# A change to a kernel

A Trainium2 kernel in raw Bass. Each change is traced through the code before it is run; then its result is given, and at the end why.

## The inputs

From the reference program:

~~~python
D_MODEL = 1024
BATCH = 1
SEQ = 256
DEPTH = 2
DEC_BATCH = 8
DEC_SEQ = 8
PAST_LEN = 2048
PAGE_SIZE = 128
PLE_DIM = 256
W_POOL = 512
POOL_WINDOWS = (2, 4, 8, 16)
N_POOL_GROUPS = 4
POOL_GROUP = W_POOL // N_POOL_GROUPS
POOL_BUF = max(POOL_WINDOWS) - 1
W_SCONV = 512
SCONV_K = 3
W_CCONV = 512
CCONV_K = 31
D_FF = 2816
N_BRANCH = 3
IN_COLS = W_POOL + 3 * W_SCONV + 2 * W_CCONV + N_BRANCH * D_MODEL
EPS = 1e-6
kernel_name = "hybrid_pool_shortconv_conformer_decoder_step"
~~~

The reference program's inputs, by name, type and shape:

~~~text
x_prompt: float32 [1, 256, 1024]
x_sample: float32 [8, 8, 1024]
p_prompt: float32 [2, 1, 256, 256]
p_sample: float32 [2, 8, 8, 256]
state_pool: float32 [2, 8, 15, 512]
state_sconv: float32 [2, 8, 2, 512]
state_cconv: float32 [2, 8, 30, 512]
g_f1_pre: float32 [2, 1024]
w_f1_gate: float32 [2, 1024, 2816]
w_f1_up: float32 [2, 1024, 2816]
w_f1_down: float32 [2, 2816, 1024]
g_f1_post: float32 [2, 1024]
g_mix_pre: float32 [2, 1024]
w_in: float32 [2, 1024, 6144]
pool_w: float32 [2, 4, 128, 128]
pool_scale: float32 [2, 512]
w_pool_out: float32 [2, 512, 1024]
sc_conv: float32 [2, 3, 512]
w_sc_out: float32 [2, 512, 1024]
cf_conv: float32 [2, 31, 512]
cf_conv_b: float32 [2, 512]
cf_ln_g: float32 [2, 512]
cf_ln_b: float32 [2, 512]
w_cf_out: float32 [2, 512, 1024]
w_o: float32 [2, 1024, 1024]
g_mix_post: float32 [2, 1024]
g_f2_pre: float32 [2, 1024]
w_f2_gate: float32 [2, 1024, 2816]
w_f2_up: float32 [2, 1024, 2816]
w_f2_down: float32 [2, 2816, 1024]
g_f2_post: float32 [2, 1024]
g_ple_pre: float32 [2, 1024]
w_ple_gate: float32 [2, 1024, 1024]
w_ple_proj: float32 [2, 256, 1024]
g_ple_post: float32 [2, 1024]
g_final: float32 [1024]
~~~

## The kernel

This version passes the check below. Parts that the changes do not touch are left out, as marked.

~~~python
from contextlib import ExitStack
import concourse.bass as bass
from concourse import mybir
F32 = mybir.dt.float32
F32R = mybir.dt.float32r
ALU = mybir.AluOpType
ACT = mybir.ActivationFunctionType
P = 128
DEPTH = 2
D = 1024
DFF = 2816
W = 512
PLE = 256
SEQ, NSEQ, SLEN = 256, 8, 8
T = SEQ + NSEQ * SLEN
TPAD = 384
DT, FT, WT, PT = D // P, DFF // P, W // P, PLE // P
EPS = 1e-6
CK, SK, WMAX = 31, 3, 16
CH, SH, AH = CK - 1, SK - 1, WMAX - 1
# ... lines 21 to 57 left out
RING3 = 4
_COLS = [("g_f1_post", DT), ("g_mix_pre", DT), ("g_mix_post", DT), ("g_f2_pre", DT), ("g_f2_post", DT),
         ("g_ple_pre", DT), ("g_ple_post", DT), ("g_next", DT), ("pool_scale", WT), ("cf_conv_b", WT),
         ("cf_ln_g", WT), ("cf_ln_b", WT), ("sc_conv", SK * WT), ("cf_conv", CK * WT)]
COL = {n: sum(k for _, k in _COLS[:i]) for i, (n, _) in enumerate(_COLS)}
NCOL = sum(k for _, k in _COLS)
FIRST_G = DEPTH * NCOL
# ... lines 65 to 68 left out
def trunk(nc, x, par, side, early, w_proj, streams, y, states):
    with ExitStack() as ctx:
        def sb(name, cols, dt=F32, where=ctx):
            return where.enter_context(nc.sbuf_tensor(name, [P, *cols], dt))
        def sem(name):
            return ctx.enter_context(nc.semaphore(name))
# ... lines 75 to 83 left out
        sg = sb("sg", [RING3, T])
        sq = sb("sq", [2, T])
        ssq = sb("ssq", [TPAD])
        rb = sb("rb", [T])
        pars = sb("pars", [NPAR])
        cur = sb("cur", [NCOL])
        ones = sb("ones", [P])
# ... lines 91 to 102 left out
            mid_hi = sb("mid_hi", [FT, T], F32R, ffn)
            mid_lo = sb("mid_lo", [FT, T], F32R, ffn)
        cbuf = sb("cbuf", [WT, padded(CH)])
        sbuf = sb("sbuf", [WT, padded(SH)])
        abuf = sb("abuf", [WT, padded(AH)])
        bg = sb("bg", [WT, T])
        cc = sb("cc", [WT, T])
# ... lines 110 to 116 left out
        ps = ctx.enter_context(nc.psum_tensor("ps", [P, 8, 512], F32))
        STATB = 7
        bc = ps[:, STATB, 64:64 + T]
        FIRST_BANKS = (4, 5, 6, 3)
# ... lines 121 to 137 left out
        squared = sem("squared")
        f_out = sem("f_out")
        summed = sem("summed")
# ... lines 141 to 146 left out
        step_t = sem("step_t")
        h_ready = sem("h_ready")
# ... lines 149 to 194 left out
        def v_moved(L, ph, n):
            return L * NMOVED + MOVED0[ph] + n + 5
        def v_sq(L, name, m):
            return L * NSQ + (m + 1 if name is None else DT + SQ0[name] + m + 1)
# ... lines 199 to 218 left out
        def part(i, buf, hist_rows, tile, at):
            row = buf[:, tile, :]
            return pad_sample(row, hist_rows, at) if i else pad_prompt(row, hist_rows, at)
# ... lines 222 to 228 stand in the diff
            def load_x(c):
                k = slice(c * (DT // 2), (c + 1) * (DT // 2))
                sp.dma_start(h[:, k, :], x.rearrange("p (k t) -> p k t", t=T)[:, k, :]).then_inc((loaded, loaded_rest)[c], 16)
            load_x(0)
            def load_pair(L, ph, pair, layer=None):
                src = streams[ph]
                for s in range(2):
                    sp.wait_ge(w_lo, L * NHALF + 4 * (PAIR0[ph] + pair) + 2 * s + 2)
                    row = ((L if layer is None else layer) * PAIRS[ph] + pair) * 2 + s
                    sp.dma_start(raw[:, 2 * s:2 * s + 2, 0:HALF[ph]],
                                 src[bass.ds(row, 1), :, :].rearrange("a p (h n) -> (a p) h n", h=2)
                                 ).then_inc(raw_in[s], 16)
            load_pair(0, "f1_up", 0)
            load_x(1)
            with sp.Fori(0, DEPTH) as L:
# ... lines 244 to 247 left out
                for ph, n, _ in PHASES:
# ... lines 249 to 252 left out
                    if ph == "f2_dn":
                        sp.wait_ge(moved, v_moved(L, "out2", DT - 1))
                        sp.dma_start(proj_raw, w_proj[bass.ds(L, 1), :, :].rearrange("a p n -> (a p) n")).then_inc(proj_in, 16)
                    if n > 2:
                        with sp.Fori(1 if ph == "f1_up" else 0, n) as i:
# ... lines 258 to 261 left out
                load_pair(L + 1, "f1_up", 0, layer=DEPTH - 1)
        @block.tensor
        def _(pe):
# ... lines 265 to 272 left out
            def pair_of_x(L, ph, pair, moved0, between={}, stat=None, banks_free=False, xl=None):
                for j in range(4):
                    wait_half(L, ph, pair, j)
                    if j < 3 and banks_free:
                        pass
                    else:
                        pe.wait_ge(moved, moved0 + j - 4)
                    for k in range(DT):
                        if xl is not None and j == 0:
                            pe.wait_ge(x_ready, xl + k + 1)
                        mm = products(ps[:, j, 0:T], j, k * P, x_hi[:, k, :], x_lo[:, k, :], k == 0, k == DT - 1)
                    mm.then_inc(halves_done, 1)
                    if j in between:
                        between[j](L, stat)
            def first_pair(L, ph, xl, stat):
                half = DT // 2
                def some(j, ks):
                    for k in ks:
                        mm = products(ps[:, FIRST_BANKS[j], 0:T], j, k * P, x_hi[:, k, :], x_lo[:, k, :], k == 0, k == DT - 1)
                    return mm
                for j in range(3):
                    wait_half(L, ph, 0, j)
                for k in range(half):
                    pe.wait_ge(x_ready, xl + k + 1)
                    for j in range(3):
                        some(j, [k])
                wait_half(L, ph, 0, 3)
                if ph == "pg":
                    pe.wait_ge(proj_act, (L + 1) * (DT - PROJ_DVE))
                some(3, range(half))
                for k in range(half, DT):
                    pe.wait_ge(x_ready, xl + k + 1)
                    for j in range(2):
                        mm = some(j, [k])
# ... lines 307 to 325 stand in the diff
                for t in range(3):
                    n = min(P, T - t * P)
                    mm = pe.matmul(ps[:, STATB, 64 + t * P:64 + t * P + n], rinv[:, t:t + 1].broadcast_to([P, P]),
                                   ident[:, 0:n], start=True, stop=True)
                mm.then_inc(bc_full, 1)
            def down(L, ph, banks_left, which, n):
                with pe.Fori(0, PAIRS[ph]) as i:
                    pe.wait_ge(moved, banks_left)
                    for j in range(4):
                        g, c = j % 2, j // 2
                        wait_half(L, ph, i, j)
                        if c == 0:
                            pe.wait_ge(f_out, v_f(L, n, 2 * i + g - 2))
                        pe.wait_ge(mid_ready, L * 2 * FT + which * FT + 2 + (c + 1) * (FT // 2))
                        for k in range(FT // 2):
                            m = c * (FT // 2) + k
                            mm = products(ps[:, g, 0:T], j, k * P, mid_hi[:, m, :], mid_lo[:, m, :], m == 0, m == FT - 1)
                        mm.then_inc(halves_done, 1)
            def narrow(L, ph, kt, rhs_hi, rhs_lo):
                for j in range(4):
                    wait_half(L, ph, 0, j)
                    for c in range(2):
                        q = 2 * j + c
                        pe.wait_ge(moved, v_moved(L, ph, q) - 4)
                        for k in range(kt):
                            mm = products(ps[:, q % 4, 0:T], j, k * 2 * P + c * P, rhs_hi[:, k, :], rhs_lo[:, k, :],
                                          k == 0, k == kt - 1)
                    mm.then_inc(halves_done, 1)
# ... lines 354 to 360 stand in the diff
                keep_warm(WARM_SUM)
                sums(L, "post1")
# ... lines 363 to 369 stand in the diff
                pe.wait_ge(yb_ready, L * WT + WT)
                narrow(L, "out0", WT, y0_hi, y0_lo)
                pair_of_x(L, "gate1", 0, v_moved(L, "gate1", 0))
                def pool_products(L, _):
                    pe.wait_ge(pw_split, L * 2 + 4)
                    for g in range(WT):
                        pe.wait_ge(pm_ready, L * WT + g + 1)
                        if g == 3:
                            pe.wait_ge(moved, v_moved(L, "gate1", 4))
                        out = ps[:, POOLW_BANKS[g], 0:T]
# ... lines 380 to 383 left out
                pair_of_x(L, "gate1", 1, v_moved(L, "gate1", 4), {1: pool_products})
                pe.wait_ge(moved, v_moved(L, "poolw", WT - 1))
# ... lines 386 to 388 left out
                pair_of_x(L, "gate2", 0, v_moved(L, "gate2", 0), {2: sums, 3: spread}, "ln")
                pair_of_x(L, "gate2", 1, v_moved(L, "gate2", 4))
# ... lines 391 to 393 left out
                pair_of_x(L, "wo", 0, v_moved(L, "out2", 8), xl=v_x(L, "m", -1))
                for j in range(4):
                    wait_half(L, "wo", 1, j)
                    pe.wait_ge(f_out, v_f(L, 1, j))
                    for k in range(DT):
                        mm = products(ps[:, j, 0:T], j, k * P, x_hi[:, k, :], x_lo[:, k, :], k == 0, k == DT - 1)
                    mm.then_inc(halves_done, 1)
                keep_warm(WARM_SUM)
                sums(L, "post2")
# ... lines 403 to 409 stand in the diff
                def project(q):
                    if q == 5:
                        pe.wait_ge(f_out, v_f(L, 2, DT - 1))
                    if q == DT - 1:
                        pe.wait_ge(proj_act, L * (DT - PROJ_DVE) + 1)
                    for k in range(PT):
                        c = (2 * PT * (q // 2) + 2 * k + q % 2) * P
                        ph, pl = p_hi[:, k * T:(k + 1) * T], p_lo[:, k * T:(k + 1) * T]
                        out = ps[:, PROJ_BANKS[q], 0:T]
                        pe.matmul(out, proj_hi[:, c:c + P], ph, start=k == 0, stop=False)
                        pe.matmul(out, proj_hi[:, c:c + P], pl, start=False, stop=False)
                        mm = pe.matmul(out, proj_lo[:, c:c + P], ph, start=False, stop=k == PT - 1)
                    mm.then_inc(proj_done, 1)
# ... lines 423 to 425 left out
                sums(L, "post3")
                project(2)
                spread(L, "post3")
                for q in range(3, DT):
# ... lines 430 to 436 stand in the diff
                keep_warm(WARM_X)
            sums(DEPTH, None)
            spread(DEPTH, None)
        @block.scalar
        def _(act):
            def split(L, ph, pair, j):
                if j % 2 == 0:
                    act.wait_ge(raw_in[j // 2], (L * NPAIR + PAIR0[ph] + pair + 1) * 16)
                act.wait_ge(halves_done, v_half(L, ph, pair, j))
                n = HALF[ph]
                act.activation(w_hi_sb[:, j, 0:n], raw[:, j, 0:n], ACT.Copy).then_inc(w_hi, 1)
            def square(src, L, name, m, par):
                act.wait_ge(summed, v_sq(L, name, m - 2))
                act.activation(sq[:, par, :], src, ACT.Square).then_inc(squared, 1)
            def finish_root(L, name):
                act.wait_ge(stat_full, v_stat(L, name))
                twice = 4.0 if name in ("post1", "post3") else 1.0
                width = W if name == "ln" else D
                e = eps[:, 1:2] if twice == 4.0 else eps[:, 0:1]
                act.activation(root[:, :], ps[:, STATB, 0:3], ACT.Sqrt, bias=e, scale=twice / width).then_inc(root_ready, 1)
            def keep_rb(L, name):
                act.wait_ge(bc_full, v_stat(L, name))
                act.activation(rb[:, :], bc, ACT.Copy).then_inc(rb_ready, 1)
            def output(src, L, name, m, par, gain):
                square(src, L, name, m, par)
                act.activation(f[:, bass.ds(m, 1), :] if not isinstance(m, int) else f[:, m, :], src, ACT.Copy,
                               scale=cur[:, bass.ds(COL[gain] + m, 1)] if not isinstance(m, int)
                               else cur[:, COL[gain] + m:COL[gain] + m + 1]).then_inc(f_out, 1)
            def last_output(src, L, name, m, par, gain, nxt):
                square(src, L, name, m, par)
# ... lines 467 to 478 stand in the diff
            def chase(L, n, pre, gain):
                if n == 2:
                    keep_product(L, 3)
                    keep_product(L, 4)
                for m in range(1, DT + 1):
                    if m < DT:
                        act.wait_ge(h_ready, L * 4 * DT + n * DT + m + 1)
                        if n == 2:
                            act.wait_ge(proj_done, x_over_proj(L, m))
                        act.activation(x_hi[:, m, :], h[:, m, :], ACT.Copy,
# ... lines 489 to 504 stand in the diff
                act.activation(out, src, ACT.Sigmoid).then_inc(sig, 1)
            def up_step(L, ph, nxt, pair, prev_pair, split_from=0):
                for j in range(4):
                    if j >= split_from:
                        split(L, nxt, pair, j)
                    if j % 2 == 1:
                        sigmoid(sg[:, j // 2, :], ga[:, j // 2, :], L, ph, 4 * prev_pair + j - 1)
            def down_step(L, ph, nxt, pair, prev_pair, name, gain, last=False):
                for j in range(4):
                    if j >= 2:
                        act.wait_ge(halves_done, v_half(L, ph, prev_pair, j) + 4)
                        if j == 3 and last:
                            last_output(ps[:, 1, 0:T], L, name, DT - 1, 1, gain, (L, nxt, pair))
                            break
# ... lines 519 to 525 stand in the diff
                    act.activation(pw_hi[:, :], pw_raw, ACT.Copy).then_inc(pw_hi_ready, 1)
                with act.Fori(2, PAIRS[up]) as i:
                    up_step(L, up, up, i, i - 1)
                up_step(L, up, dn, 0, PAIRS[up] - 1)
                if up == "f2_up":
                    act.wait_ge(proj_in, L * 16 + 16)
                    act.wait_ge(halves_done, v_half(L, up, PAIRS[up] - 1, 3) + 4)
                    act.activation(proj_hi, proj_raw, ACT.Copy).then_inc(proj_hi_ready, 1)
                act.preload_act_table(ACT.Sqrt)
                with act.Fori(1, PAIRS[dn]) as i:
                    down_step(L, dn, dn, i, i - 1, name, gain)
                down_step(L, dn, after, 0, PAIRS[dn] - 1, name, gain, last=True)
            tap_of_3 = iter(range(1, CK))
            def product3(L):
# ... lines 540 to 545 left out
                if k > RING3:
                    act.wait_ge(tap3, L * (CK - 1) + k - RING3)
                c = COL["cf_conv"] + k * WT + 3
                for i in range(2):
                    op = act.activation(tok(i, sg[:, k % RING3, :]), part(i, cbuf, CH, 3, k), ACT.Copy, scale=cur[:, c:c + 1])
                op.then_inc(prod3, 1)
            def gates(L, ph, group, name, m0, nxt, pair):
                for j in range(4):
                    split(L, nxt, pair, j)
# ... lines 555 to 558 left out
            for m in range(DT):
                if m == 0:
                    act.wait_ge(loaded, 32)
                if m == DT // 2:
                    for j in range(4):
                        split(0, "f1_up", 0, j)
                    act.wait_ge(loaded_rest, 16)
                act.activation(x_hi[:, m, :], h[:, m, :], ACT.Copy,
                               scale=pars[:, FIRST_G + m:FIRST_G + m + 1]).then_inc(xhi_ready, 1)
                if m >= 2:
                    act.wait_ge(summed, m - 1)
                act.activation(sq[:, m % 2, :], h[:, m, :], ACT.Square).then_inc(squared, 1)
            with act.Fori(0, DEPTH) as L:
                keep_norm(L, None, "f1_up")
                act.wait_ge(par_ready, L + 1)
                ffn(L, "f1_up", "f1_dn", "glu", "post1", "g_f1_post")
                chase(L, 0, "pre1", "g_mix_pre")
                keep_norm(L, "pre1", "glu")
# ... lines 577 to 583 stand in the diff
                            act.activation(sg[:, j // 2, :], gb[:, j // 2, :], ACT.Sigmoid).then_inc(sig, 1)
                for nxt in (("short", 1), ("pool", 0), ("bgate", 0), ("gate0", 0)):
                    for j in range(4):
                        split(L, *nxt, j)
# ... lines 588 to 600 left out
                for j in range(4):
                    split(L, "out1", 0, j)
                    sigmoid(gate[:, 4 + j, :], ga[:, j % 2, :], L, *(("gate1", 4 + j) if j < 2 else ("gate1b", j - 2)))
                    if j == 1:
                        for g in range(WT):
                            act.wait_ge(poolw_done, L * WT + g + 1)
                            act.activation(y0_hi[:, g, :], ps[:, POOLW_BANKS[g], 0:T], ACT.Copy,
                                           scale=cur[:, COL["pool_scale"] + g:COL["pool_scale"] + g + 1]).then_inc(ya_hi, 1)
                for j in range(4):
                    split(L, "gate2", 0, j)
                for j in range(4):
                    split(L, "gate2", 1, j)
                    if j < 2:
                        for t in (2 * j, 2 * j + 1):
                            act.wait_ge(ln_step, L * 3 * WT + t + 1)
                            square(cc[:, t, :], L, "ln", t, t % 2)
# ... lines 617 to 621 left out
                for t in range(WT):
                    act.wait_ge(ln_step, L * 3 * WT + WT + t + 1)
                    act.activation(sg[:, t, :], cc[:, t, :], ACT.Sigmoid,
                                   scale=cur[:, COL["cf_ln_g"] + t:COL["cf_ln_g"] + t + 1],
                                   bias=cur[:, COL["cf_ln_b"] + t:COL["cf_ln_b"] + t + 1]).then_inc(ln_sig, 1)
                for j in range(4):
                    split(L, "out2", 0, j)
                    sigmoid(gate[:, 4 + j, :], ga[:, j % 2, :], L, "gate2", 4 + j)
                    if j < 2:
                        for t in (j, j + 2):
                            act.wait_ge((silu_even, silu_odd)[j], L * 2 + t // 2 + 1)
                            act.activation(y1_hi[:, t, :], cc[:, t, :], ACT.Copy).then_inc(yc_hi, 1)
                for j in range(4):
                    if j < 3:
                        split(L, "wo", 0, j)
                    for m in (2 * j, 2 * j + 1):
                        act.wait_ge(added, L * 2 * DT + DT + m + 1)
                        act.activation(x_hi[:, m, :], f[:, m, :], ACT.Copy).then_inc(xhi_ready, 1)
                act.preload_act_table(ACT.Sqrt)
                split(L, "wo", 0, 3)
                for pair, nxt in ((0, ("wo", 1)), (1, ("f2_up", 0))):
                    for j in range(4):
                        act.wait_ge(halves_done, v_half(L, "wo", pair, j) + 4)
                        if pair == 1 and j == 3:
                            last_output(ps[:, 3, 0:T], L, "post2", DT - 1, 1, "g_mix_post", (L, "f2_up", 0))
                            break
                        output(ps[:, j, 0:T], L, "post2", 4 * pair + j, j % 2, "g_mix_post")
                        split(L, *nxt, j)
                chase(L, 1, "pre2", "g_f2_pre")
                keep_norm(L, "pre2", "f2_up")
                act.wait_ge(staged, L * 6 + 6)
                act.dma_start(states[bass.ds(L, 1), :, :].rearrange("a p n -> (a p) n"), hist[:, :]).then_inc(stored, 16)
                ffn(L, "f2_up", "f2_dn", "pg", "post3", "g_f2_post")
                chase(L, 2, "pre3", "g_ple_pre")
# ... lines 656 to 662 stand in the diff
                    sigmoid(sg[:, m % RING3, :], ga[:, m % 2, :], L, "pg", m)
                    if m:
                        act.wait_ge(ple_out, L * DT + m)
                        output(gate[:, m - 1, :], L, "post4", m - 1, (m - 1) % 2, "g_ple_post")
                    if pair == 1 and j < 2:
                        split(L + 1, "f1_up", 0, j)
                act.wait_ge(ple_out, L * DT + DT)
                last_output(gate[:, DT - 1, :], L, "post4", DT - 1, 1, "g_ple_post", (L + 1, "f1_up", 0))
# ... lines 671 to 679 left out
        def _(dve):
            def split(L, ph, pair, j):
                dve.wait_ge(w_hi, v_half(L, ph, pair, j))
                n = HALF[ph]
                dve.tensor_tensor(w_lo_sb[:, j, 0:n], raw[:, j, 0:n], w_hi_sb[:, j, 0:n].bitcast(F32),
                                  ALU.subtract).then_inc(w_lo, 1)
            def add_square(L, name, m, par, src=None):
# ... lines 687 to 712 stand in the diff
                    else:
                        dve.wait_ge(xhi_ready, v_xhi(L, b, m))
                    dve.scalar_tensor_tensor(x_lo[:, m, :], h[:, m, :], cur[:, g + m:g + m + 1],
                                             x_hi[:, m, :].bitcast(F32), ALU.mult, ALU.subtract).then_inc(x_ready, 1)
# ... lines 717 to 719 left out
                invert(L, post)
                if n == 2:
                    keep_product(L, 2)
# ... lines 723 to 753 stand in the diff
            def up_step(L, ph, which, nxt, pair, prev_pair, banks, split_from=0):
                for j in range(4):
                    g = j // 2
                    dve.wait_ge(halves_done, v_half(L, ph, prev_pair, j) + 4)
                    if j % 2 == 0:
                        dve.wait_ge(mid_ready, L * 2 * FT + which * FT + 2 * prev_pair + g + 1)
                    move((ga, gb)[j % 2][:, g, :], banks[j])
                    if j >= split_from:
# ... lines 762 to 773 stand in the diff
                    dve.tensor_tensor(pw_lo[:, :], pw_raw, pw_hi[:, :].bitcast(F32), ALU.subtract).then_inc(pw_split, 1)
                with dve.Fori(2, PAIRS[up]) as i:
                    up_step(L, up, which, up, i, i - 1, range(4))
                up_step(L, up, which, dn, 0, PAIRS[up] - 1, range(4))
                if up == "f2_up":
# ... lines 779 to 783 left out
                down_step(L, after, 0, PAIRS[dn] - 1, name, last=True)
            def gate_step(L, ph, group, pair, nxt, sname, m0, banks=range(4), taps=(), short=False):
                for j in range(4):
# ... lines 787 to 789 left out
                    split(L, *nxt, j)
# ... lines 791 to 795 left out
            def long_taps(L, n):
                for _ in range(n):
                    k, t = next(todo)
                    c = COL["cf_conv"] + k * WT + t
                    if k == 0:
                        dve.wait_ge(glu_ready, L * WT + t + 1)
                    for i in range(2):
                        src, dst = part(i, cbuf, CH, t, k), tok(i, cc[:, t, :])
                        if k == 0:
                            b = COL["cf_conv_b"] + t
                            dve.tensor_scalar(dst, src, cur[:, c:c + 1], cur[:, b:b + 1], ALU.mult, ALU.add).then_inc(tap, 1)
                        else:
                            dve.wait_ge(tap, L * NTAP + 2 * TAP_AT[k - 1, t] + i + 1)
                            dve.scalar_tensor_tensor(dst, src, cur[:, c:c + 1], dst, ALU.mult, ALU.add).then_inc(tap, 1)
            NC3 = (2 * SK + 1) * WT
            def short_conv(L, t):
                dve.wait_ge(cv_ready, L * WT + t + 1)
                for k in range(SK):
                    c = COL["sc_conv"] + k * WT + t
                    for i in range(2):
                        src, dst = part(i, sbuf, SH, t, k), tok(i, f[:, t, :])
                        if k == 0:
                            dve.tensor_scalar(dst, src, cur[:, c:c + 1], None, ALU.mult).then_inc(c3, 1)
                        else:
                            dve.wait_ge(c3, L * NC3 + 2 * SK * t + 2 * (k - 1) + i + 1)
                            dve.scalar_tensor_tensor(dst, src, cur[:, c:c + 1], dst, ALU.mult, ALU.add).then_inc(c3, 1)
            def short_gate(L, t):
                dve.wait_ge(c3, L * NC3 + 2 * SK * (t + 1))
                dve.wait_ge(moved, v_moved(L, "bgate", t))
                dve.tensor_tensor(f[:, t, :], f[:, t, :], bg[:, t, :], ALU.mult).then_inc(c3, 1)
            dve.memset(ssq[:, T:TPAD], 0.0).then_inc(w_lo, 4)
            dve.memset(ones[:, :], 1.0).then_inc(moved, 4)
# ... lines 828 to 830 left out
            for m in range(DT):
                if m == 0:
                    dve.wait_ge(loaded, 32)
                if m == DT // 2:
                    for j in range(4):
                        split(0, "f1_up", 0, j)
# ... lines 837 to 840 left out
                add_square(0, None, m, m % 2)
            with dve.Fori(0, DEPTH) as L:
                dve.wait_ge(x_ready, L * NX + DT)
                dve.tensor_copy(cur[:, :], pars[:, bass.ds(L * NCOL, NCOL)]).then_inc(par_ready, 1)
                dve.wait_ge(par_ready, L + 1)
                keep_norm(L, 0, None, "f1_up")
                ffn(L, "f1_up", "f1_dn", "glu", 0, "post1")
                boundary(L, 0, "b1", "post1", "pre1", "g_mix_pre", (L, "glu", 0))
                keep_norm(L, 1, "pre1", "glu")
                for n, (ph, pair, nxt) in enumerate([("glu", 0, ("glu", 1)), ("glu", 1, ("short", 0)),
                                                     ("short", 0, ("short", 1)), ("short", 1, ("pool", 0))]):
                    for j in range(4):
                        dve.wait_ge(halves_done, v_half(L, ph, pair, j) + 4)
# ... lines 854 to 860 stand in the diff
                dve.wait_ge(hist_in, L * 6 + 6)
                for j in range(4):
                    dve.wait_ge(halves_done, v_half(L, "pool", 0, j) + 4)
                    dve.tensor_tensor(part(0, abuf, AH, j, AH), prompt(ps[:, j, 0:T]), prompt(rb), ALU.mult)
                    dve.tensor_tensor(part(1, abuf, AH, j, AH), sample(ps[:, j, 0:T]), sample(rb), ALU.mult).then_inc(moved, 1)
                    split(L, "bgate", 0, j)
                    long_taps(L, 3)
                for j in range(4):
                    dve.wait_ge(halves_done, v_half(L, "bgate", 0, j) + 4)
                    move(bg[:, j, :], j)
# ... lines 871 to 876 left out
                for j in range(4):
                    dve.wait_ge(halves_done, v_half(L, "out0", 0, j) + 4)
                    for m in (2 * j, 2 * j + 1):
                        dve.wait_ge(sig, v_sig(L, "gate0", m))
                        dve.tensor_tensor(f[:, m, :], ps[:, m % 4, 0:T], gate[:, m, :], ALU.mult).then_inc(moved, 1)
# ... lines 882 to 884 left out
                for j in range(4):
# ... lines 886 to 889 left out
                    if j == 1:
                        for g in range(WT):
                            dve.wait_ge(ya_hi, L * WT + g + 1)
                            c = COL["pool_scale"] + g
# ... lines 894 to 896 left out
                def add_branch(b, nxt, xlo):
                    for j in range(4):
# ... lines 899 to 902 left out
                        for m in (2 * j, 2 * j + 1):
# ... lines 904 to 907 left out
                            dve.tensor_tensor(gb[:, m % 2, :], ps[:, m % 4, 0:T], gate[:, m, :], ALU.mult).then_inc(moved, 1)
# ... lines 909 to 917 left out
                for t in range(WT):
                    dve.tensor_tensor(cc[:, t, :], cc[:, t, :], bc, ALU.subtract).then_inc(ln_step, 1)
                for j in range(4):
# ... lines 921 to 926 left out
                    if j < 2:
                        add_square(L, "ln", 2 * j, 0)
                        add_square(L, "ln", 2 * j + 1, 1)
                dve.wait_ge(bc_full, v_stat(L, "ln"))
                for t in range(WT):
                    dve.tensor_tensor(cc[:, t, :], cc[:, t, :], bc, ALU.mult).then_inc(ln_step, 1)
                for t in range(WT):
                    dve.wait_ge(ln_sig, L * WT + t + 1)
                    g, b = COL["cf_ln_g"] + t, COL["cf_ln_b"] + t
                    dve.tensor_scalar(cc[:, t, :], cc[:, t, :], cur[:, g:g + 1], cur[:, b:b + 1], ALU.mult, ALU.add).then_inc(ln_step, 1)
                for t in (0, 2):
                    dve.wait_ge(ln_step, L * 3 * WT + 2 * WT + t + 1)
                    dve.tensor_tensor(cc[:, t, :], cc[:, t, :], sg[:, t, :], ALU.mult).then_inc(silu_even, 1)
                for j in range(4):
# ... lines 941 to 944 left out
                    if j == 0:
                        for t in (0, 2):
                            dve.wait_ge(yc_hi, L * WT + t // 2 + 1)
                            dve.tensor_tensor(y1_lo[:, t, :], cc[:, t, :], y1_hi[:, t, :].bitcast(F32), ALU.subtract).then_inc(yc_even, 1)
# ... lines 949 to 956 stand in the diff
                ffn(L, "f2_up", "f2_dn", "pg", 1, "post3")
                boundary(L, 2, "b3", "post3", "pre3", "g_ple_pre", (L, "pg", 0))
                keep_norm(L, 3, "pre3", "pg")
                def embed(m):
                    dve.wait_ge(sig, v_sig(L, "pg", m))
                    dve.tensor_tensor(gate[:, m, :], gate[:, m, :], sg[:, m % RING3, :], ALU.mult).then_inc(ple_out, 1)
                for m in range(DT):
                    pair, j = divmod(m, 4)
                    dve.wait_ge(halves_done, v_half(L, "pg", pair, j) + 4)
                    if m >= 2:
                        dve.wait_ge(sig, v_sig(L, "pg", m - 2))
                    move(ga[:, m % 2, :], (FIRST_BANKS if pair == 0 else range(4))[j])
                    if m >= 1:
# ... lines 970 to 980 stand in the diff
            for m in range(DT):
                c = COL["g_next"] + m
                dve.scalar_tensor_tensor(f[:, m, :], h[:, m, :], cur[:, c:c + 1], rb[:, :], ALU.mult, ALU.mult).then_inc(y_ready, 1)
        @block.gpsimd
        def _(pool):
# ... lines 986 to 995 stand in the diff
                    n = (L * 2 * FT + which * FT + m) * 3
                    pool.wait_ge(moved, v_moved(L, ph, 4 * pair + 2 * g + 1))
                    pool.tensor_tensor(gb[:, g, :], ga[:, g, :], gb[:, g, :], ALU.mult).then_inc(swi, 1)
                    pool.wait_ge(swi, n + 1)
                    pool.wait_ge(sig, v_sig(L, "f1" if which == 0 else "f2", m))
                    pool.tensor_tensor(gb[:, g, :], gb[:, g, :], sg[:, g, :], ALU.mult).then_inc(swi, 1)
# ... lines 1002 to 1009 left out
            def add3(L, n=1):
                for _ in range(n):
# ... lines 1012 to 1017 left out
                    pool.tensor_tensor(cc[:, 3, :], cc[:, 3, :], sg[:, k % RING3, :], ALU.add).then_inc(tap3, 1)
            def pooling(L, g):
                n = L * NPS + steps[g]
                w, wide = 2 << g, padded(AH)
                src, s = abuf[:, g, :], 0
                pool.wait_ge(moved, v_moved(L, "pool", g))
                for k in range(g + 1):
                    a, d = 2 * (1 << k) - 1, 1 << k
                    dst = win[:, k % 2, :]
                    pool.tensor_tensor(dst[:, a:wide], src[:, a:wide], src[:, a - d:wide - d], ALU.add).then_inc(pstep, 1)
# ... lines 1028 to 1031 left out
                    src = dst
                c = COUNTS + g * AH
                pool.tensor_tensor(src[:, AH:AH + w - 1], src[:, AH:AH + w - 1], pars[:, c:c + w - 1], ALU.mult).then_inc(pstep, 1)
                s += 1
                wait_alone(pstep, n + s)
                pool.tensor_scalar(src[:, AH:wide], src[:, AH:wide], 1.0 / w, None, ALU.mult).then_inc(pstep, 1)
# ... lines 1038 to 1040 left out
                pool.tensor_tensor(prompt(pmf), pad_prompt(src, AH, AH), pad_prompt(a, AH, AH), ALU.subtract).then_inc(pstep, 1)
                pool.tensor_tensor(sample(pmf), pad_sample(src, AH, AH), pad_sample(a, AH, AH), ALU.subtract).then_inc(pstep, 1)
# ... lines 1043 to 1054 left out
            pool.memset(sg[:, 1, :], 0.0).then_inc(f_out, 2)
            pool.memset(sg[:, 0, :], 0.0).then_inc(pw_split, 2)
            pool.wait_ge(const_ready, 4)
            pool.affine_select(out=ident[:, :], in_=ident[:, :], compare_op=ALU.not_equal, fill=1.0, base=0,
                               pattern=[[-1, P]], channel_multiplier=1).then_inc(const_ready, 1)
            pool.wait_ge(const_ready, 5)
            pool.memset(gb[:, 0, :], 0.0).then_inc(const_ready, 1)
# ... lines 1062 to 1068 stand in the diff
                    pool.memset(buf[:, :, 0:k], 0.0).then_inc(hist_in, 1)
                    for t in range(WT):
                        cp = pool.tensor_copy(pad_sample(buf[:, t, :], k, 0, k),
# ... lines 1072 to 1074 left out
                for t in range(WT):
                    pool.wait_ge(sig, v_sig(L, "glu", t))
                    for view in (0, 1):
                        dst = pad_sample(cbuf[:, t, :], CH, CH) if view else pad_prompt(cbuf[:, t, :], CH, CH)
                        pick = sample if view else prompt
                        op = pool.tensor_tensor(dst, pick(ga[:, t % 2, :]), pick(sg[:, t % 2, :]), ALU.mult)
                    op.then_inc(glu_ready, 1)
                for t in range(WT):
                    pool.wait_ge(moved, v_moved(L, "short", 2 * t + 1))
# ... lines 1084 to 1113 left out
                def add_branch(b):
                    for m in range(DT):
                        pool.wait_ge(moved, v_moved(L, f"out{b}", m))
                        if b == 2:
                            pool.wait_ge(added, L * 2 * DT + m + 1)
                        pool.tensor_tensor(f[:, m, :], f[:, m, :], gb[:, m % 2, :], ALU.add).then_inc(added, 1)
                for t in range(1, WT):
# ... lines 1121 to 1125 left out
                    pool.tensor_tensor(pmf[:, :], cc[:, 0, :] if t == 1 else pmf[:, :], cc[:, t, :], ALU.add).then_inc(ln_sum, 1)
                add_branch(1)
                for t in (1, 3):
                    pool.wait_ge(ln_step, L * 3 * WT + 2 * WT + t + 1)
                    pool.tensor_tensor(cc[:, t, :], cc[:, t, :], sg[:, t, :], ALU.mult).then_inc(silu_odd, 1)
                for t in (1, 3):
# ... lines 1132 to 1148 stand in the diff
def _slots(halves):
    import numpy as np
    d, n, t = halves.shape[:3]
    a = halves.reshape(d, n // 2, 2, t, P, P).transpose(0, 1, 4, 2, 3, 5)
    return np.ascontiguousarray(a.reshape(d * (n // 2), P, 2 * t * P))
def _layout(i):
# ... lines 1155 to 1168 left out
    st["glu"], st["short"] = _slots(pairs(blk(4), blk(5))), _slots(pairs(blk(1), blk(3)))
# ... lines 1170 to 1176 left out
    st["pg"] = _slots(_tiles(i["w_ple_gate"], DT, DT).swapaxes(1, 2))
# ... lines 1178 to 1181 left out
    nxt = np.concatenate([i["g_f1_pre"][1:], i["g_final"][None]])
    blocks = []
    for l in range(DEPTH):
        src = dict({n: i[n][l] for n, _ in _COLS if n != "g_next"}, g_next=nxt[l])
# ... lines 1186 to 1231 left out
~~~

## The check

Each version is built for the chip and then run in the instruction-level simulator with its race detector on. The run must end, and the outputs must be finite and agree with the reference within bounds. A version can fail by a data race, a semaphore race, a deadlock, NaN or inf, wrong values, a read of memory that it has not written, or a refusal by the build. The simulator fills memory that was never written with NaN and refuses most reads of bytes that still belong to an earlier tile. The race detector takes semaphore waits and drains, with what follows from them, as order. Queue order serves between TensorE's matmuls and transposes, except in the row-tile case below; on another engine it does not order a compute instruction's write after an earlier compute instruction's read, whatever the distance. It also counts as data races, when nothing orders them, two engines on one PSUM bank and 32-partition quadrant, reads included; two matmuls from different row tiles of one tiling mode into one bank and quadrant; and two Pool instructions in which different Q7 cores both read or both write the same 16 partitions, the cores being counted from each operand's start partition. A wait on an engine's compute instruction covers its earlier compute instructions. Most reads of SBUF or PSUM bytes last written under another tensor's name are refused, padding included.

## Change 1, to the kernel above

~~~diff
--- before.py
+++ after.py
@@ -222,7 +222,8 @@
         def tok(i, row):
             return sample(row) if i else prompt(row)
         STEP = [ga[:, 0, :], ga[:, 1, :], gb[:, 0, :], gb[:, 1, :]]
-        CHASE_SQ = [sg[:, i, :] for i in range(RING3)] + [sq[:, i, :] for i in range(2)]
+        CHASE_SQ = [bg[:, i, :] for i in range(WT)] + [cc[:, i, :] for i in range(WT)]
+        TAILED = ("post1", "post2", "post3", "post4")
         @block.sync
         def _(sp):
             sp.dma_start(pars[:, :], par).then_inc(loaded, 16)
@@ -307,19 +308,25 @@
                         if k == DT - 1:
                             mm.then_inc(halves_done, 1)
                 some(2, range(half, DT)).then_inc(halves_done, 1)
-                some(3, [half])
+                some(3, range(half, DT - 1))
                 sums(L, stat)
-                some(3, range(half + 1, DT - 1))
-                spread(L, stat)
                 some(3, [DT - 1]).then_inc(halves_done, 1)
             def keep_warm(n):
                 for _ in range(n):
                     pe.matmul(ps[:, FIRST_BANKS[2], 0:P], ident[:, :], ident[:, :], start=True, stop=True)
             def sums(L, name):
                 n = WT if name == "ln" else DT
+                tailed = name in TAILED
                 pe.wait_ge(summed, v_sq(L, name, n - 1))
                 for t in range(3):
-                    mm = pe.matmul(ps[:, STATB, t:t + 1], ssq[:, t * P:(t + 1) * P], ones[:, 0:1], start=True, stop=True)
+                    mm = pe.matmul(ps[:, STATB, t:t + 1], ssq[:, t * P:(t + 1) * P], ones[:, 0:1], start=t == 0,
+                                   stop=not tailed, skip_group_check=True)
+                if tailed:
+                    pe.wait_ge(squared, v_sq(L, name, n - 1))
+                    for t in range(3):
+                        n = min(P, T - t * P)
+                        mm = pe.matmul(ps[0:n, STATB, t:t + 1], sq[:, 1, t * P:t * P + n], ones[:, 0:1], start=False,
+                                       stop=True, skip_group_check=True)
                 mm.then_inc(stat_full, 1)
             def spread(L, name):
                 pe.wait_ge(rinv_ready, v_stat(L, name))
@@ -354,7 +361,7 @@
             pe.wait_ge(const_ready, 6)
             with pe.Fori(0, DEPTH) as L:
                 first_pair(L, "f1_up", L * NX, None)
-                pair_of_x(L, "f1_up", 1, v_moved(L, "f1_up", 4), banks_free=True)
+                pair_of_x(L, "f1_up", 1, v_moved(L, "f1_up", 4), {0: spread}, None, banks_free=True)
                 with pe.Fori(2, PAIRS["f1_up"]) as i:
                     pair_of_x(L, "f1_up", i, v_moved(L, "f1_up", 4 * i))
                 down(L, "f1_dn", v_moved(L, "f1_up", 4 * PAIRS["f1_up"] - 3), 0, 0)
@@ -363,7 +370,7 @@
                 spread(L, "post1")
                 keep_warm(WARM_X)
                 first_pair(L, "glu", v_x(L, "b1", -1), "pre1")
-                pair_of_x(L, "glu", 1, v_moved(L, "glu", 4), banks_free=True)
+                pair_of_x(L, "glu", 1, v_moved(L, "glu", 4), {0: spread}, "pre1", banks_free=True)
                 for ph in ("short", "pool", "bgate", "gate0"):
                     for i in range(PAIRS[ph]):
                         pair_of_x(L, ph, i, v_moved(L, ph, 4 * i))
@@ -403,7 +410,7 @@
                 spread(L, "post2")
                 keep_warm(WARM_X)
                 first_pair(L, "f2_up", v_x(L, "b2", -1), "pre2")
-                pair_of_x(L, "f2_up", 1, v_moved(L, "f2_up", 4), banks_free=True)
+                pair_of_x(L, "f2_up", 1, v_moved(L, "f2_up", 4), {0: spread}, "pre2", banks_free=True)
                 with pe.Fori(2, PAIRS["f2_up"]) as i:
                     pair_of_x(L, "f2_up", i, v_moved(L, "f2_up", 4 * i))
                 down(L, "f2_dn", v_moved(L, "f2_up", 4 * PAIRS["f2_up"] - 3), 1, 2)
@@ -430,7 +437,7 @@
                     project(q)
                 pe.wait_ge(proj_dve, L * PROJ_DVE + PROJ_DVE)
                 first_pair(L, "pg", v_x(L, "b3", -1), "pre3")
-                pair_of_x(L, "pg", 1, v_moved(L, "pg", 4), banks_free=True)
+                pair_of_x(L, "pg", 1, v_moved(L, "pg", 4), {0: spread}, "pre3", banks_free=True)
                 keep_warm(2 * WARM_SUM)
                 sums(L, "post4")
                 spread(L, "post4")
@@ -467,12 +474,12 @@
                 if name == "post4":
                     act.preload_act_table(ACT.Sqrt)
                 else:
-                    split(*nxt, 3)
+                    act.activation(f[:, m, :], src, ACT.Copy, scale=cur[:, COL[gain] + m:COL[gain] + m + 1]).then_inc(f_out, 1)
                 finish_root(L, name)
                 if name == "post4":
+                    act.activation(f[:, m, :], src, ACT.Copy, scale=cur[:, COL[gain] + m:COL[gain] + m + 1]).then_inc(f_out, 1)
                     split(*nxt, 2)
-                    split(*nxt, 3)
-                act.activation(f[:, m, :], src, ACT.Copy, scale=cur[:, COL[gain] + m:COL[gain] + m + 1]).then_inc(f_out, 1)
+                split(*nxt, 3)
             def keep_product(L, q):
                 act.wait_ge(proj_done, L * DT + q + 1)
                 act.activation(gate[:, q, :], ps[:, PROJ_BANKS[q], 0:T], ACT.Copy).then_inc(proj_act, 1)
@@ -489,16 +496,15 @@
                                        scale=cur[:, COL[gain] + m:COL[gain] + m + 1]).then_inc(xhi_ready, 1)
                     else:
                         act.wait_ge(h_ready, L * 4 * DT + n * DT + m)
-                    if m > len(CHASE_SQ):
-                        act.wait_ge(summed, v_sq(L, pre, m - 1 - len(CHASE_SQ)))
-                    act.activation(CHASE_SQ[(m - 1) % len(CHASE_SQ)], h[:, m - 1, :], ACT.Square).then_inc(squared, 1)
+                    act.activation(CHASE_SQ[m - 1], h[:, m - 1, :], ACT.Square).then_inc(squared, 1)
                     if n == 2 and m + 4 < DT:
                         keep_product(L, m + 4)
             def keep_norm(L, pre, ph):
                 split(L, ph, 1, 0)
+                split(L, ph, 1, 1)
                 finish_root(L, pre)
                 act.preload_act_table(ACT.Sigmoid)
-                split(L, ph, 1, 1)
+                split(L, ph, 1, 2)
                 keep_rb(L, pre)
             def sigmoid(out, src, L, ph, n):
                 act.wait_ge(moved, v_moved(L, ph, n))
@@ -519,7 +525,7 @@
                         output(ps[:, j % 2, 0:T], L, name, 2 * prev_pair + j % 2, j % 2, gain)
                     split(L, nxt, pair, j)
             def ffn(L, up, dn, after, name, gain):
-                up_step(L, up, up, 1, 0, split_from=2)
+                up_step(L, up, up, 1, 0, split_from=3)
                 if up == "f1_up":
                     act.wait_ge(early_in, L * 16 + 16)
                     act.activation(p_hi[:, :], p_raw, ACT.Copy).then_inc(pw_hi_ready, 1)
@@ -577,7 +583,7 @@
                 for pair in range(2):
                     nxt = [("glu", 1), ("short", 0)][pair]
                     for j in range(4):
-                        if pair or j >= 2:
+                        if pair or j >= 3:
                             split(L, nxt[0], nxt[1], j)
                         if j % 2 == 1:
                             act.wait_ge(moved, v_moved(L, "glu", 4 * pair + j))
@@ -656,7 +662,7 @@
                 keep_norm(L, "pre3", "pg")
                 for m in range(DT):
                     pair, j = divmod(m, 4)
-                    if pair == 0 and j >= 2:
+                    if pair == 0 and j >= 3:
                         split(L, "pg", 1, j)
                     if m >= 4:
                         act.wait_ge(ple_out, L * DT + m - 3)
@@ -687,26 +693,30 @@
                 dve.wait_ge(squared, v_sq(L, name, m))
                 first = isinstance(m, int) and m == 0
                 src = sq[:, par, :] if src is None else src
+                ends = name in TAILED and isinstance(m, int) and m == DT - 2
                 if first:
                     dve.tensor_copy(ssq[:, 0:T], src).then_inc(summed, 1)
                 else:
                     dve.wait_ge(summed, v_sq(L, name, m - 1))
-                    dve.tensor_tensor(ssq[:, 0:T], ssq[:, 0:T], src, ALU.add).then_inc(summed, 1)
+                    dve.tensor_tensor(ssq[:, 0:T], ssq[:, 0:T], src, ALU.add).then_inc(summed, 2 if ends else 1)
             def invert(L, name):
                 dve.wait_ge(root_ready, v_stat(L, name))
                 dve.reciprocal(rinv[:, :], root[:, :]).then_inc(rinv_ready, 1)
             def keep_product(L, q):
                 dve.wait_ge(proj_done, L * DT + q + 1)
                 dve.tensor_copy(gate[:, q, :], ps[:, PROJ_BANKS[q], 0:T]).then_inc(proj_dve, 1)
-            EARLY_ADDS = 5
             def boundary(L, n, b, post, pre, gain, nxt):
                 g = COL[gain]
+                before = L * 4 * DT + n * DT
                 def step(i):
                     if i >= len(STEP):
-                        dve.wait_ge(h_ready, L * 4 * DT + n * DT + i - len(STEP) + 1)
+                        dve.wait_ge(h_ready, before + i - len(STEP) + 1)
                     if i == DT - 1:
                         dve.wait_ge(f_out, v_f(L, n, i))
                     dve.tensor_tensor(STEP[i % len(STEP)], f[:, i, :], bc, ALU.mult).then_inc(step_t, 1)
+                def new_h(i):
+                    dve.wait_ge(step_t, before + i + 1)
+                    dve.tensor_tensor(h[:, i, :], h[:, i, :], STEP[i % len(STEP)], ALU.add).then_inc(h_ready, 1)
                 def x_low(m):
                     if m == 0:
                         dve.wait_ge(x0_hi, L * 4 + n + 1)
@@ -723,31 +733,30 @@
                 dve.wait_ge(bc_full, v_stat(L, post))
                 dve.wait_ge(f_out, v_f(L, n, DT - 2))
                 step(0)
-                dve.wait_ge(step_t, L * 4 * DT + n * DT + 1)
-                dve.tensor_tensor(h[:, 0, :], h[:, 0, :], STEP[0], ALU.add).then_inc(h_ready, 1)
-                step(1)
-                dve.wait_ge(h_ready, L * 4 * DT + n * DT + 1)
+                new_h(0)
+                dve.wait_ge(h_ready, before + 1)
                 if n == 2:
                     dve.wait_ge(proj_done, x_over_proj(L, 0))
                 dve.tensor_scalar(x_hi[:, 0, :], h[:, 0, :], cur[:, g:g + 1], None, ALU.mult).then_inc(x0_hi, 1)
+                step(1)
                 x_low(0)
-                step(2)
-                for i in range(2, DT + 1):
-                    if i + 1 < DT:
-                        step(i + 1)
+                new_h(1)
+                for i in range(2, DT):
+                    step(i)
+                    new_h(i)
                     x_low(i - 1)
                     if i == 4:
                         if n == 3:
                             dve.wait_ge(w_lo, v_half(L + 1, "f1_up", 0, 2) + 4)
                         split(*nxt, 3)
-                    if 3 <= i < 3 + EARLY_ADDS:
-                        add_square(L, pre, i - 3, None, CHASE_SQ[i - 3])
-                for m in range(EARLY_ADDS, DT):
-                    add_square(L, pre, m, None, CHASE_SQ[m % len(CHASE_SQ)])
+                x_low(DT - 1)
+                for m in range(DT):
+                    add_square(L, pre, m, None, CHASE_SQ[m])
             def keep_norm(L, n, pre, ph):
                 split(L, ph, 1, 0)
+                split(L, ph, 1, 1)
                 invert(L, pre)
-                split(L, ph, 1, 1)
+                split(L, ph, 1, 2)
                 dve.wait_ge(rb_ready, L * 4 + n + 1)
             def move(out, bank):
                 dve.tensor_tensor(out, ps[:, bank, 0:T], rb[:, :], ALU.mult).then_inc(moved, 1)
@@ -762,12 +771,12 @@
                         split(L, nxt, pair, j)
             def down_step(L, nxt, pair, prev_pair, name, last=False):
                 for j in range(4):
-                    if j >= 2:
+                    if j == 2 or j == 3 and not last:
                         add_square(L, name, 2 * prev_pair + j % 2, j % 2)
                     if j < 3 or not last:
                         split(L, nxt, pair, j)
             def ffn(L, up, dn, after, which, name):
-                up_step(L, up, which, up, 1, 0, FIRST_BANKS, split_from=2)
+                up_step(L, up, which, up, 1, 0, FIRST_BANKS, split_from=3)
                 if up == "f1_up":
                     dve.wait_ge(pw_hi_ready, L * 2 + 2)
                     dve.tensor_tensor(p_lo[:, :], p_raw, p_hi[:, :].bitcast(F32), ALU.subtract).then_inc(pw_split, 1)
@@ -854,7 +863,7 @@
                         if j % 2 == 0 and n > 0:
                             dve.wait_ge(glu_ready if n < 3 else cv_ready, L * WT + (2 * n - 2 if n < 3 else 0) + j // 2 + 1)
                         move((ga, gb)[j % 2][:, j // 2, :], FIRST_BANKS[j] if n == 0 else j)
-                        if n or j >= 2:
+                        if n or j >= 3:
                             split(L, *nxt, j)
                         if n >= 1:
                             long_taps(L, 3 if n > 1 else (1, 3, 3, 3)[j])
@@ -949,8 +958,8 @@
                 add_branch(2, ("wo", 0), True)
                 for pair, nxt in ((0, ("wo", 1)), (1, ("f2_up", 0))):
                     for j in range(4):
-                        add_square(L, "post2", 4 * pair + j, j % 2)
                         if pair == 0 or j < 3:
+                            add_square(L, "post2", 4 * pair + j, j % 2)
                             split(L, *nxt, j)
                 boundary(L, 1, "b2", "post2", "pre2", "g_f2_pre", (L, "f2_up", 0))
                 keep_norm(L, 2, "pre2", "f2_up")
@@ -970,11 +979,10 @@
                         embed(m - 1)
                     if m >= 2:
                         add_square(L, "post4", m - 2, m % 2)
-                    if pair == 0 and j >= 2:
+                    if pair == 0 and j >= 3:
                         split(L, "pg", 1, j)
                 embed(DT - 1)
-                for m in (DT - 2, DT - 1):
-                    add_square(L, "post4", m, m % 2)
+                add_square(L, "post4", DT - 2, 0)
                 boundary(L, 3, "b4", "post4", "pre4", "g_next", (L + 1, "f1_up", 0))
             invert(DEPTH, None)
             dve.wait_ge(rb_ready, DEPTH * 4 + 1)
@@ -986,10 +994,6 @@
             def wait_alone(s, value):
                 pool.wait_ge(s, value)
                 pool.sem_inc(tick, 1)
-            def update_h(L, n):
-                for m in range(1, DT):
-                    pool.wait_ge(step_t, L * 4 * DT + n * DT + m + 1)
-                    pool.tensor_tensor(h[:, m, :], h[:, m, :], STEP[m % len(STEP)], ALU.add).then_inc(h_ready, 1)
             def hidden(L, ph, which, pair):
                 for g in range(2):
                     m = 2 * pair + g
@@ -1062,7 +1066,7 @@
             with pool.Fori(0, DEPTH) as L:
                 with pool.Fori(0, PAIRS["f1_up"]) as i:
                     hidden(L, "f1_up", 0, i)
-                update_h(L, 0)
+                wait_alone(step_t, L * 4 * DT + 1)
                 wait_alone(side_in, L * 16 + 16)
                 at = 0
                 for buf, k in ((cbuf, CH), (sbuf, SH), (abuf, AH)):
@@ -1132,17 +1136,14 @@
                     pool.wait_ge(yc_hi, L * WT + 2 + t // 2 + 1)
                     pool.tensor_tensor(y1_lo[:, t, :], cc[:, t, :], y1_hi[:, t, :].bitcast(F32), ALU.subtract).then_inc(yc_odd, 1)
                 add_branch(2)
-                update_h(L, 1)
                 with pool.Fori(0, PAIRS["f2_up"]) as i:
                     hidden(L, "f2_up", 1, i)
-                update_h(L, 2)
                 wait_alone(w_lo, v_half(L, "pg", 1, 3) + 4)
                 for j in range(3):
                     pool.wait_ge(w_hi, v_half(L + 1, "f1_up", 0, j))
                     n = HALF["f1_up"]
                     pool.tensor_tensor(w_lo_sb[:, j, 0:n], raw[:, j, 0:n], w_hi_sb[:, j, 0:n].bitcast(F32),
                                        ALU.subtract).then_inc(w_lo, 1)
-                update_h(L, 3)
 def _tiles(w, rows, cols):
     w = w.reshape(*w.shape[:-2], rows, P, cols, P)
     return w.swapaxes(-3, -2)
~~~

### Trace

1. Inventory, in diff order.
- `CHASE_SQ` moves from sg/sq to bg[0..3] and cc[0..3]; `TAILED` is new.
- `first_pair`: sums now comes just before the last product of half 3, and spread is gone.
- `sums`: only t=0 starts; for TAILED names the eighth square (sq[:,1]) enters bank 7 through three extra matmuls that wait on `squared`.
- Four `pair_of_x(...,1,...)` calls run spread after j=0.
- ACT `last_output`: f is written before the splits. `chase`: the summed wait is removed. `keep_norm`: splits 0, 1, root, 2, rb.
- Split thresholds go 2 to 3 in ffn, glu and pg, on ACT and DVE.
- DVE `add_square`: inc 2 at m=6. `boundary`: DVE does all h updates and adds the squares at the end. The m=7 adds of the post names are dropped.
- Pool: `update_h` is gone; a `step_t` wait guards the history fill.

2. Counts of `summed`. For post1, the `down_step` calls before the last one have prev_pair 0..2, so m=0..5, one each. The last call has prev_pair 3 as an int, j=2, m=6, inc 2: 5+1 then +2 gives 8. PE waits v_sq(7), which is base+8. post2: m=0..3, then 4, 5, 6. post4: the loop adds m-2 = 0..5, then `add_square(L, "post4", DT - 2, 0)`. All total 8. `ends` needs an int m; all three pass ints there. ACT's square m=7 waits v_sq(5), the earlier reader of sq[:,1]. These counts agree.

3. Arithmetic in bank 7. By the Trainium skill's PSUM page, a starting matmul clears the bits of the whole bank, and a later non-starting one overwrites where the bit is clear. t=0 clears all and sets column 0; t=1 and t=2 find clear bits and overwrite, then set them. The tail adds into columns 0, 1, 2, with n=128, 128, 64. Column 2, rows 64..127 keep the sums of ssq[:,320:384], memset to 0. All operands are F32 in SBUF, output base partition 0. The shadowed `n` in the tail loop is assigned after both waits used it. Spread's start=True clears bits only after ACT has read the stats. The values are right.

4. Is sq[:,1] overwritten while PE reads it? The next users are ln squares (after post1) and post3 squares (after post2). ACT has by then passed `act.wait_ge(bc_full, v_stat(L, name))` in `keep_rb` for the pre stat, incremented by PE later than the tail matmuls. After post3 the post4 squares have the same shield. ssq: `tensor_copy` for pre m=0 follows the DVE wait `bc_full` of post. Both are ordered.

5. Deadlock through the moved spread. First pair: halves 0, 1 and 2 are incremented, then sums waits for eight summed. DVE adds come after x_low(7), which needs only ACT's x_hi and h_ready. ACT's chase waits on h_ready, proj_done and earlier products, none behind sums. Then ACT split(1,0) and split(1,1) need halves (0,0), (0,1), done; the root needs stat_full; split(1,2) needs half (0,2), done before sums. PE finishes half 3 and runs pair 1 j=0, needing DVE split (1,0), issued before `invert`. Spread waits rinv_ready, satisfied by invert; bc_full then frees `keep_rb`. PE j=1,2 need w_lo (1,1) and (1,2), both before DVE's rb wait. j=3 waits for moved index 3. No cycle appears. Splits 0, 1, 2 in keep_norm plus j>=3 later make four per pair on both engines.

6. Bank 7 conflicts. DVE steps read bc of post. PE's sums(pre) waits for DVE adds issued after step(7). ACT's root read precedes rinv_ready through root_ready. ACT's rb copy precedes the next sums(post), which waits for later DVE and ACT work. Ordered.

7. DVE boundary, by hand with `before`=B. step(0), new_h(0) waits step_t B+1; x_hi[0] waits h_ready B+1; step(1); x_low(0) waits x0_hi; new_h(1) waits step_t B+2. i=2: step(2), new_h(2), x_low(1). i=4: step(4) waits h_ready B+1, covering the read of STEP[0] by new_h(0). i=7: step waits B+4 and f_out(7). x_low(7) follows. x_low(m) waits xhi_ready, which ACT raises after h_ready B+m+1, so h is ordered on DVE too. After the loop `move` overwrites ga/gb that DVE itself read in new_h(7); queue order would not serve. add_square(7) waits `squared`, which ACT raises after h_ready B+8, so the read is covered. `h_ready` and `step_t` now have one incrementer each.

8. Removed summed wait in chase: eight distinct tiles, m-1 = 0..7, so no reuse within one chase. Across boundaries ACT has waited on `moved`, raised after the DVE adds.

9. bg and cc by phase. `mid_hi`/`mid_lo` are allocated in the `ffn` stack, and bg and cc seem to reuse their bytes. Does a square meet a live mid? Chase 0 and 2 start after h_ready, behind bc_full, behind every down matmul. Chase 1: the cc readers (y1_hi, y1_lo) are done before out2 products. After chase 1 and 3, Pool's `hidden` waits moved of the next up phase, later than the adds, before writing mid. After chase 0, the long_taps write to cc at k=0 waits `glu_ready`, from Pool after sig, after moved, so DVE's own reads are covered; `move(bg...)` waits halves_done from PE, which waited on moved values after the adds. Each square is written under the name by which it is read. Does p_hi share these bytes? It is filled while mid is live and read at the project step, with bg and cc rewritten between, so it cannot. The declarations of proj_raw are left out; proj_hi is filled while mid is live, which keeps it off those bytes.

10. Pool. The history fill of cbuf waits step_t L*32+1, which DVE raises after bc_full of post1, after all down matmuls, so it does not hit live mid. In pg the w_lo chain stands: Pool waits `v_half(L, "pg", 1, 3) + 4` and w_hi 0..2; DVE waits Pool's third before split 3. ACT's w_hi index 2 for post4 comes after f and the root; the root waits only for PE.

11. last_output: f[:,7] is now written earlier. For post2 its readers (x_hi, x_lo of wo) finished before the wo halves that ACT waited on. For post3, project(5) waits f_out(7), not behind sums in a cycle, since f_out comes before the root wait. In the chase for n=2, ACT keep_product(3) releases project(7), as `proj_act` +1 asks.

12. Weighing: no fault was found. The riskiest access is the reuse of bg/cc over mid storage together with DVE's same-engine overwrites; `dve.wait_ge(squared, v_sq(L, name, m))` and `glu_ready` close those overwrites on ga/gb and cc. Residual doubt lies in left-out lines 717 to 719 and the buffer views. The forecast is a pass.

Verdict before the run: it passes the check (chance of passing: 82 in 100).

### Result

The version passed the check. It also gave the right result on a Trainium2 chip.

## Why change 1 passed

A near version read memory that it had not written, or went out of bounds:

~~~text
RuntimeError: Attempt to read data for sbuf tensor mid_hi (id: 32) accessed memory that's potentially conflicting with
  - cbuf (line 72, 
~~~

From that version to this one:

~~~diff
--- before.py
+++ after.py
@@ -1067,4 +1067,5 @@
                 with pool.Fori(0, PAIRS["f1_up"]) as i:
                     hidden(L, "f1_up", 0, i)
+                wait_alone(step_t, L * 4 * DT + 1)
                 wait_alone(side_in, L * 16 + 16)
                 at = 0
~~~

The place that could most easily break is Pool's history fill, starting `pool.memset(buf[:, :, 0:k], 0.0)` on `cbuf`. The near version's message shows `cbuf` sharing bytes with `mid_hi`. Pool gets there once `hidden` has finished, but TensorE may still be in `down(L, "f1_dn", ...)`, reading `mid_hi[:, m, :]`.

In the kernel before the change, `update_h(L, 0)` stood at this point. Its `pool.wait_ge(step_t, ...)` ordered the fill behind the down products as a side effect. The change moves the h updates to DVE and deletes that call, so the order needs its own wait: `wait_alone(step_t, L * 4 * DT + 1)`.

DVE raises `step_t` to L * 32 + 1 in `step(0)`, after `dve.wait_ge(bc_full, v_stat(L, post))`. TensorE raises that `bc_full` in `spread(L, "post1")`, later than every f1_dn matmul. The wait therefore covers all reads of mid.

The near version differs only by lacking this line, and it was refused on a read of `mid_hi` in memory conflicting with `cbuf`. The deciding rule, that most reads of bytes last written under another tensor's name are refused, comes from the check and the message. Without the wait, a real overwrite of live operands on a chip is likely, but not run.

The trace in hindsight. Step 10 decided it: it named the history fill, the value L*32+1 and the chain through `bc_full` of post1 to the down matmuls. Recounted: `summed` gives 6 + 2 = 8, STEP reuse at i=4 waits h_ready B+1, and i=7 waits B+4.

Step 9 rested on left-out declarations ("seem to reuse their bytes"). The near message confirms an overlap for `cbuf` with `mid_hi`; the part printed, which is cut short, names neither `bg` nor `cc`. The pass settles the doubt in step 12 about lines 717 to 719 and the buffer views for the simulator. The chip run shows a right result.

Step 12 ranked the bg/cc reuse as riskiest; the near run shows the fill in step 10 was the access that one missing line exposes.

To carry over. When work moves off an engine and its block of waits is deleted, check what the next instructions on that engine overwrite, above all buffers sharing bytes with operands another engine may still be reading, and find the wait that now orders them.
